# A change to a kernel

A Trainium2 kernel in raw Bass. Each change is traced through the code before it is run; then its result is given, and at the end why.

## The inputs

From the reference program:

~~~python
D_MODEL = 1024
BATCH = 1
SEQ = 128
DEPTH = 2
DEC_BATCH = 1
DEC_SEQ = 512
PAST_LEN = 128
GRID_W = 64
HEAD_DIM = 64
NA_HEADS = 8
NA_WIDTH = NA_HEADS * HEAD_DIM
FNET_GROUPS = 4
FNET_GROUP_DIM = 128
FNET_WIDTH = FNET_GROUPS * FNET_GROUP_DIM
WIN_ROWS = 8
WIN_COLS = 16
D_FF = 2816
N_SUB = 3
N_MOD = 3 * N_SUB
IN_WIDTH = 3 * NA_WIDTH + FNET_WIDTH + 2 * D_MODEL
Q_BLOCK = 128
ATTN_SCALE = HEAD_DIM ** -0.5
ALPHA = (2 * DEPTH) ** 0.25
BETA = (8 * DEPTH) ** -0.25
LN_EPS = 1e-5
NEG_INF = -1e30
kernel_name = 'hybrid_fnet_natten_macaron_deepnorm_step'
_drawn_inputs = setup_inputs
def setup_inputs(seed: int = 0) -> dict:
    key = jax.random.key(seed)
    ks = jax.random.split(key, 20)
    nrm = lambda k_, shape, s: jax.random.normal(k_, shape, jnp.float32) * s
    return {
        'x_prompt': nrm(ks[0], (BATCH, SEQ, D_MODEL), 1.0),
        'x_sample': nrm(ks[1], (DEC_BATCH, DEC_SEQ, D_MODEL), 1.0),
        'cache_k': nrm(ks[2], (DEC_BATCH, DEPTH, NA_HEADS, PAST_LEN, HEAD_DIM), 1.0),
        'cache_v': nrm(ks[3], (DEC_BATCH, DEPTH, NA_HEADS, PAST_LEN, HEAD_DIM), 1.0),
        'c': nrm(ks[4], (DEC_BATCH, D_MODEL), 1.0),
        'c_ctx': nrm(ks[5], (D_MODEL,), 1.0),
        'w_ada': nrm(ks[6], (DEPTH, D_MODEL, N_MOD * D_MODEL), 0.5 * D_MODEL ** -0.5),
        'b_ada': nrm(ks[7], (DEPTH, N_MOD * D_MODEL), 0.01),
        'ln_g': 1.0 + nrm(ks[8], (DEPTH, N_SUB, D_MODEL), 0.01),
        'ln_b': nrm(ks[9], (DEPTH, N_SUB, D_MODEL), 0.01),
        'w_ff1_up': nrm(ks[10], (DEPTH, D_MODEL, 2 * D_FF), D_MODEL ** -0.5),
        'w_ff1_down': nrm(ks[11], (DEPTH, D_FF, D_MODEL), BETA * D_FF ** -0.5),
        'w_in': nrm(ks[12], (DEPTH, D_MODEL, IN_WIDTH), D_MODEL ** -0.5),
        'rpb': nrm(ks[13], (DEPTH, NA_HEADS, 2 * WIN_ROWS - 1, 2 * WIN_COLS - 1), 0.02),
        'w_fourier': nrm(ks[14], (DEPTH, FNET_WIDTH, D_MODEL), BETA * FNET_WIDTH ** -0.5),
        'w_na_out': nrm(ks[15], (DEPTH, NA_WIDTH, D_MODEL), BETA * NA_WIDTH ** -0.5),
        'w_out': nrm(ks[16], (DEPTH, D_MODEL, D_MODEL), BETA * D_MODEL ** -0.5),
        'w_ff2_up': nrm(ks[17], (DEPTH, D_MODEL, 2 * D_FF), D_MODEL ** -0.5),
        'w_ff2_down': nrm(ks[18], (DEPTH, D_FF, D_MODEL), BETA * D_FF ** -0.5),
    }
def setup_inputs(seed=0):
    import zlib
    import numpy as np
    out = dict(_drawn_inputs(seed))
    spreads = {}
    factors = {'cache_k': 8.0, 'cache_v': 8.0, 'b_ada': 4.264, 'rpb': 8.0, 'w_na_out': 3.68}
    for name, (base, spread) in spreads.items():
        noise = np.random.default_rng([zlib.crc32(name.encode()), seed]).standard_normal(out[name].shape)
        drawn = base * np.exp(spread * noise) if base else spread * noise
        out[name] = __import__('jax').numpy.asarray(drawn.astype(out[name].dtype))
    for name, factor in factors.items():
        out[name] = (out[name] * factor).astype(out[name].dtype)
    return out
~~~

## The kernel

This version passes the check below. Parts that the changes do not touch are left out, as marked.

~~~python
import numpy as np
from contextlib import ExitStack
import concourse.bass as bass
import concourse.mybir as mybir
F32 = mybir.dt.float32
F32R = mybir.dt.float32r
BF16 = mybir.dt.bfloat16
ALU = mybir.AluOpType
ACT = mybir.ActivationFunctionType
AX_X = mybir.AxisListType.X
P = 128
D = 1024
KD = D // P
# ... lines 14 to 18 left out
HEADS, HD = 8, 64
NA = HEADS * HD
GRID_W, ROWS = 64, LAT // 64
WIN = 16
ATTN_SCALE = HD ** -0.5
# ... lines 24 to 40 left out
ADA_SUB = 3 * KD
TILES = 92
USES = 199
PIECES = 11
OPERANDS = (("part", 0), ("sum", 0), ("sum", 1), ("part", 1), ("sum", 2), ("sum", 3), ("part", 3))
SEVEN = 16
DOWN_PAIRS = (4, 2)
LATE_PAIRS = 1
BIAS_STEPS = {1: (0,), 2: (1,), 3: (2,), 4: (3,), 6: (4, 5)}
HALFW = LAT // 2
# ... lines 51 to 58 stand in the diff
        self.base, self.n = first, 0
    def at(self, back=0):
        return self.base + (self.n - back)
    def next(self, k=1):
        self.n += k
        return self.at()
def over(eng, trips, steps, body, met):
# ... lines 66 to 78 left out
def build(nc, a):
    ctx = ExitStack()
    with ctx:
        def sb(name, shape, dt=F32):
            return ctx.enter_context(nc.sbuf_tensor(name, shape, dt))
        def sem(name):
            return ctx.enter_context(nc.semaphore(name))
# ... lines 86 to 98 left out
        ident = sb("ident", [P, P])
# ... lines 100 to 105 left out
        mods = [sb(f"mods{s}", [P, 2, ADA_SUB]) for s in range(3)]
# ... lines 107 to 112 left out
        def at(name, off, shape, dt=F32):
            size = 4 * int(np.prod(shape[1:]))
            assert off + size <= zone_bytes, (name, off + size)
            return nc.alloc_sbuf_tensor_at(name, shape, dt, offset=z0 + off)
# ... lines 117 to 134 left out
        def last_cols(h):
            return slice(LAST_CUT * h, T if h else LAST_CUT)
# ... lines 137 to 166 left out
        def kept_block(w, j):
            hi, lo = w
            if lo is None:
# ... lines 170 to 172 left out
        def in_rows(x):
            return x.rearrange("p (a b c) n -> p a b (c n)", a=2, b=4)
        spare_o = [spare("spare_o0", 0, 8192), spare("spare_o1", 16384, 24576)]
        cst = at("cst", 33792, [P, 4, P])
        warm = at("warm", 49152, [P, 1])
        ccol = at("ccol", 49184, [P, KD, 2])
        scol = at("scol", 49248, [P, KD, 2])
# ... lines 180 to 186 stand in the diff
        G = at("G", 19456, [P, 4, TW * ROWS])
        ckT = at("ckT", 25600, [P, 4, P])
        mask = at("mask", 27648, [P, 3, 256])
        stat = at("stat", 30720, [P, 8, 4])
        pr = at("pr", 30848, [P, 4, 384])
        PT = at("PT", 36992, [P, 4, 384])
        PWl = at("PWl", 43136, [P, 2, LAT], F32R)
# ... lines 194 to 202 left out
        Oh = at("Oh", 0, [P, 4, T], F32R)
        Ol = at("Ol", 10240, [P, 4, T], F32R)
        Yh = at("Yh", 20480, [P, 4, T], F32R)
        Yl = at("Yl", 30720, [P, 4, T], F32R)
        Mh = at("Mh", 51200, [P, KD, T], F32R)
        Ml = at("Ml", 71680, [P, KD, T], F32R)
        sig = at("sig", 40960, [P, 4, 2, HT])
# ... lines 210 to 217 stand in the diff
            return psum[:, i % 2, 0:w]
        def turned(i, lo, hi):
            return psum[:, 2 + i % 2, lo:hi]
        def head_out(n, e):
            return psum[HD * e:HD * e + HD, 4 + n % 2, 0:P]
        def heads_out(n):
            return psum[:, 4 + n % 2, 0:P]
        def piece_out(f, w):
            return psum[:, 6 + f % 2, 0:w]
# ... lines 227 to 233 left out
        def query(hh, po, hp, j):
            if hh == 0:
                return qT[po:po + HD, hp, j * P:(j + 1) * P]
            return OT[po:po + HD, 2 + hp, j * P:(j + 1) * P]
# ... lines 238 to 240 left out
        s_cst = sem("const_loaded")
# ... lines 242 to 244 left out
        s_wsplit = sem("w_split")
        s_wstart = sem("w_tile_started")
        s_aload = [sem(f"ada_loaded{s}") for s in range(2)]
        s_adone = sem("ada_chunk_done")
        s_ada0 = [sem(f"first_ada_loaded{k}") for k in range(KD)]
        s_craw = [sem(f"c_loaded{v}") for v in range(2)]
        s_bada = sem("bada_loaded")
# ... lines 252 to 257 stand in the diff
        s_scaled = sem("x_scaled")
        s_init = sem("constants_ready")
        s_full = sem("psum_full")
        s_free = sem("psum_free")
        s_func = sem("function_done")
        s_h = sem("hidden_ready")
        s_dve = sem("vector_step")
        s_mods = sem("mods_ready")
        s_u32 = sem("modulated")
        s_u = sem("u_ready")
# ... lines 268 to 315 left out
        def make(which, **other):
            per = dict(PER_LAYER)
            sems = dict(
                tile=s_wstart, use=s_free, full=s_full, func=s_func, h=s_h, mods=s_mods, u32=s_u32,
                sum=s_sum, added=s_added, sqsum=s_sqsum, var=s_var, std=s_std, u=s_u, mean=s_mean, xc=s_xc, sq=s_sq, xn=s_xn, y=s_y, att=s_att, max=s_max, scl=s_scl,
                sc=s_sc, exp=s_exp, of=s_of, fill=s_fill, fev=s_fev, fhi=s_fhi, pt=s_pt, ptc=s_ptc, o=s_o, mix=s_mix, mrg=s_mrg,
                kv=s_kv, ada=s_adone, dve=s_dve, wraw=s_wload[0], whi=s_whi, wsum=s_wsum,
                ophi=s_ophi, opsplit=s_opsplit, prod=s_prod, snap=s_snap, late=s_late, add=s_add, hsum=s_hsum, hhi=s_hhi,
                tsum=s_tsum, thi=s_thi, tlow=s_tlow)
            first = dict(use=4, tile=1, ada=1, u=2 * KD, u32=2 * KD, mrg=4, add=1) | other
            return {k: Count(sems[k], per[k], first.get(k, 0)) for k in which}
        @block.sync
# ... lines 328 to 335 stand in the diff
                sp.dma_start(X[:, k, :], a["xT"][k]).then_inc(s_x[k], 16)
            def condition(v):
                sp.dma_start(csilu[:, v, :], a["c" if v == 0 else "c_ctx"].partition_broadcast(P)).then_inc(s_craw[v], 16)
            def first_tile(s):
                sp.dma_start(w_raw[:, s, :, :], a["wstream"][s]).then_inc(s_wload[s], 16)
            chunks_of(0)
            condition(0)
            chunks_of(3)
# ... lines 344 to 359 stand in the diff
            for t in range(2, 20):
                sp.wait_ge(s_wsplit, t - 1)
                sp.dma_start(w_raw[:, t % 2, :, :], a["wstream"][t]).then_inc(s_wload[t % 2], 16)
                if t >= 4:
                    c = t - 4
                    first = (QTILE - 1 - c) * ROWS
                    sp.dma_start(a["gath"][:, c * ROWS:(c + 1) * ROWS, :], a["rpb"][:, :, first:first + TW * ROWS])\
                        .then_inc(s_gath, 16)
            with sp.Fori(10, DEPTH * TILES // 2) as j:
                for s in range(2):
                    sp.wait_ge(s_wsplit, j * 2 + (s - 1))
                    sp.dma_start(w_raw[:, s, :, :], a["wstream"][j * 2 + s]).then_inc(s_wload[s], 16)
            for h in range(2):
                for k in range(KD):
                    cols = slice(LAST_CUT * h, T if h else LAST_CUT)
                    sp.wait_ge(s_y, DEPTH * PER_LAYER["y"] - 2 * KD + (h * KD + k + 1))
                    sp.dma_start(a["yT"][k][:, cols], X[:, k, cols]).then_inc(s_out, 16)
            sp.wait_ge(s_out, 16 * 2 * KD)
        @block.tensor
        def _(pe):
# ... lines 380 to 387 left out
            def take(spare=None):
                pe.wait_ge(s_wsplit, tile.at())
                tile.next()
                if spare is not None:
                    return spare
                slot[0] ^= 1
                return w_hi[:, slot[0] ^ 1, :, :], w_lo[:, slot[0] ^ 1, :, :]
            def started(mm, tiles=1):
                mm.then_inc(s_wstart, tiles)
            class Tiles:
                def __init__(self):
                    self.left = 0
                def block(self, n=1):
                    if self.left == 0:
                        self.now = take()
# ... lines 403 to 421 left out
            def stationary(tiles, outs, moving, nk, ready=None):
                for k in range(nk):
                    if ready is not None:
                        ready(k)
                    wh, wl = tiles.block()
                    wh, wl = wh[:, 0, :], wl[:, 0, :]
                    for i, (out, mv) in enumerate(zip(outs, moving)):
                        rh, rl = mv(k)
                        m1 = pe.matmul(out, wh, rh, start=(k == 0), stop=False)
                        tiles.started(m1)
# ... lines 432 to 448 left out
            def down_halves(nk, mh, ml, ready, spares):
                kept = []
                for h in range(2):
                    for pair in range(KD // 2):
# ... lines 453 to 455 left out
                        for b in range(2):
                            n = 2 * pair + b
                            for k in range(nk):
# ... lines 459 to 461 left out
                                if t == len(kept):
                                    kept.append(take(spares[t - 2] if t >= 2 else None))
# ... lines 464 to 501 left out
            def last_down(nk, mh, ml, ready, spares):
                kept = []
                for h in range(2):
                    for pair in range(KD // 2):
# ... lines 506 to 508 left out
                        for b in range(2):
                            n = 2 * pair + b
                            for k in range(nk):
# ... lines 512 to 514 left out
                                if t == len(kept):
                                    kept.append(take(spares[t - 2] if t >= 2 else None))
# ... lines 517 to 534 left out
            def down(nk, mh, ml, n0, n1, tiles, ready=None):
                for n in range(n0, n1):
                    u = next_use()
                    mm = stationary(tiles, [bank(u, h, 0, HT) for h in range(2)],
                                    [half(mh, ml, h) for h in range(2)], nk, ready if n == n0 else None)
                    filled(mm)
            def pairs(trips, tiles_per, uses_per, body, extra=()):
                assert tiles_per % 2 == 0 and uses_per % 4 == 0
                start = use_no[0]
                over(pe, trips, [(tile, tiles_per), (use, uses_per), (C["full"], uses_per)]
                     + list(extra), body, pe_met)
                use_no[0] = start + uses_per * trips
            def u_ready(h, k):
                pe.wait_ge(s_u, C["u"].at() + (h * KD + k + 1))
            def both(tiles, h, per_k):
                us = [next_use() for _ in tiles]
                for k in range(KD):
                    u_ready(h, k)
                    for u, t in zip(us, tiles):
                        for b in range(2):
# ... lines 555 to 558 left out
                            if per_k is not None:
# ... lines 560 to 578 left out
            def first_up():
                tiles = [take(), take()]
                both(tiles, 0, started)
                un = next_use()
                mean_of(un)
                late = [take(spare_f)]
                one(late[0], 0)
                variance_of(un)
                late.append(take(spare_h))
                one(late[1], 0)
                both(tiles, 1, None)
                one(late[0], 1, 2)
# ... lines 591 to 604 stand in the diff
                        wh, wl = [w[:, b * KD + k, :] for w in t]
                        rh, rl = half(Uh, Ul, h)(k)
                        out = bank(u, b, 0, HT)
                        m1 = pe.matmul(out, wh, rh, start=(k == 0), stop=False)
                        if (t, h, b, k) == (tiles[0], 0, 0, 0):
                            started(m1)
                        pe.matmul(out, wh, rl, start=False, stop=False)
# ... lines 612 to 625 stand in the diff
                one(late, 0, 2)
                one(late, 1)
                late = take(spare_h)
                one(late, 0, 1)
                one(late, 1)
                C["u"].next(2 * KD)
            def seven_products(i):
# ... lines 633 to 664 left out
            def ffn(pending, last=False):
# ... lines 666 to 669 left out
                for group, size in enumerate(GROUPS):
                    def up(i):
                        tiles = Tiles()
                        for m in range(2):
                            pair = tiles.block(16)
                            for h in range(2):
                                u = next_use()
                                for b in range(2):
                                    for k in range(KD):
# ... lines 679 to 682 left out
                                        tiles.started(m1)
# ... lines 684 to 705 left out
            def attention(hh):
# ... lines 707 to 711 left out
                for n in range(STEPS + 2):
                    if n < STEPS:
# ... lines 714 to 722 left out
                        if j < QB:
                            for e in range(2):
                                po = HD * e
                                pe.matmul(scores(e, 256), query(hh, po, hp, j),
                                          kT[po:po + HD, hp, KEY0[j] * ROWS:KEY0[j] * ROWS + 256], start=True, stop=True)
                            for e in range(2):
                                po = HD * e
                                pe.matmul(psum[:, e, 256:384], query(hh, po, hp, j),
                                          ckT[po:po + HD, 2 * hh + hp, :], start=True, stop=True).then_inc(s_sc, 1)
                        else:
                            for e in range(2):
                                po = HD * e
                                pe.matmul(scores(e, P), query(hh, po, hp, QB), kT[po:po + HD, hp, LAT:T],
                                          start=True, stop=True).then_inc(s_sc, 1)
                        C["sc"].next(2)
                    if n >= 2:
# ... lines 739 to 745 left out
                        for t, v in enumerate(vt):
                            for e, b in enumerate(units(n - 2)):
                                h = UNIT[b][0]
                                mm = pe.matmul(head_out(n, e), V[:, v, h * HD:(h + 1) * HD],
# ... lines 750 to 753 left out
                    if 1 <= n <= STEPS:
                        if n == 1:
                            pair_evacuated(1)
                        for b in units(n - 1):
                            pe.wait_ge(s_scl, C["scl"].next())
                            for t in range(width(b) // P):
                                mm = pe.transpose(turned(b, t * P, (t + 1) * P), pr[:, b % 4, t * P:(t + 1) * P],
                                                  ident[:, :])
# ... lines 762 to 800 left out
            def later_query(h, low_ready, begun=0, between=None):
                u = next_use()
                rh, rl = [[x[:, k, h * HT:(h + 1) * HT] for k in range(KD)] for x in (Uh, Ul)]
                for b in range(2):
                    for k in range(KD):
# ... lines 806 to 812 left out
                        if between is not None and (b, k) == (0, 3):
# ... lines 814 to 821 left out
            def fourier_pieces():
# ... lines 823 to 848 left out
                def channel_piece(f, g):
                    out = piece_out(f, LAT)
                    for c, cols in ((0, slice(0, HALFW)), (1, slice(HALFW, LAT))):
# ... lines 852 to 854 left out
                def context_channels(f):
                    ch, cl = [c[:, 2:4, :] for c in (cst_h, cst_l)]
                    for g in range(2):
                        fh, fl = [x[:, 4, g * P:(g + 1) * P] for x in (Fh, Fl)]
                        mm = products(psum[:, 6 + f % 2, 256 * g:256 * g + 256], (fh, fl), (ch, cl), True, True)
                    return mm
                def context_tokens(f, stored):
                    pe.wait_ge(s_fev, stored + f)
                    products(psum[:, 6 + f % 2, 256:258], (cst_h[:, 0, :], cst_l[:, 0, :]),
# ... lines 864 to 873 left out
                    if f in (7, 8):
                        return channel_piece(f, f - 7)
                    if f == 9:
                        return context_channels(f)
                    return context_tokens(f, stored)
                return piece
# ... lines 880 to 886 stand in the diff
                mean_of(un)
                v_tile = take(spare_v)
                first_values(v_tile)
                query_tile = tile.at()
                tile.next()
                pe.wait_ge(s_whi, query_tile)
                later_query(0, lambda: pe.wait_ge(s_wsplit, query_tile), between=lambda: variance_of(un))
                both(tiles, 1, None)
# ... lines 895 to 899 left out
                tiles = Tiles()
                for m in range(2):
                    u = next_use()
                    filled(stationary(tiles, [bank(u, h, 0, HT) for h in range(2)],
                                      [half(Uh, Ul, h) for h in range(2)], KD))
                attention_stored()
                v_tile = take()
# ... lines 907 to 911 left out
                def gates(i):
                    tiles = Tiles()
                    for pair in range(2):
                        for m in range(2):
                            blk = tiles.block(16)
                            for h in range(2):
# ... lines 918 to 921 left out
                                for b in range(2):
                                    for k in range(KD):
# ... lines 924 to 927 left out
                                        tiles.started(m1)
# ... lines 929 to 931 left out
                        blk = tiles.block(16)
                        if pair == 0:
                            pe.wait_ge(s_mix, C["mix"].at())
                        for m in range(2):
                            for h in range(2):
                                u = next_use()
                                for b, src in enumerate(((Yh, Yl), (Oh, Ol))):
                                    for k in range(4):
# ... lines 940 to 943 left out
                                        tiles.started(m1)
# ... lines 945 to 961 left out
        def _(act):
            C = make("use full func mods u32 u xc sq added var std xn y att max exp pt ptc o of fill fhi mrg ada kv wraw whi wsum prod snap late add hsum tsum".split())
            use = C["use"]
            w_slot, raw_slot = [0], [0]
            def round_tile(back=0, spare=None):
                r = raw_slot[0]
                raw_slot[0] ^= 1
                if r == 0:
                    C["wraw"].next(16)
                act.wait_ge(s_wload[r], C["wraw"].at())
                C["whi"].next()
                act.wait_ge(s_wstart, C["whi"].at(back))
                if spare is None:
                    hi = w_hi[:, w_slot[0], :, :]
                    w_slot[0] ^= 1
                else:
                    hi = spare[0][:, :, :]
                act.activation(hi, w_raw[:, r, :, :], ACT.Copy).then_inc(s_whi, 1)
            op_raw = [0]
            def round_operand(j):
# ... lines 982 to 991 left out
                act.activation(two_rows(operand(w_hi, j, w_slot[0])), operand_source(op_raw[0], j), ACT.Copy)\
# ... lines 993 to 1001 left out
            def copy_product(n, bank_):
                act.activation(snaps[:, n, :], bank_, ACT.Copy).then_inc(s_snap, 1)
                C["snap"].next()
            def seven_products(at, prepare):
# ... lines 1006 to 1036 left out
                for h in (1, 0):
                    act.wait_ge(s_hsum, C["hsum"].next())
                    act.activation(Hh[:, at, h * HT:(h + 1) * HT], hf[:, h, :], ACT.Copy)\
# ... lines 1040 to 1043 left out
            def seven_run(size):
                other_operands()
                def next_tile(j):
                    if j == 3:
                        round_tile()
                for e in range(size):
                    seven_products(e, round_operand if e < size - 1 else next_tile)
            def round_token_sums(k):
                act.wait_ge(s_tsum, C["tsum"].next(6))
                act.activation(token_split(Th, k), snaps[:, :, :], ACT.Copy).then_inc(s_thi, 1)
            def down_tiles_of_six():
                round_tile()
                ada_pair()
                round_token_sums(2)
                round_tile()
# ... lines 1059 to 1061 left out
            def down_tiles(pairs):
                for i in range(2):
                    round_tile()
                    ada_pair()
                    ada_pair()
                    if i == 0:
                        round_tile()
# ... lines 1069 to 1107 left out
            def last_sublayer(l, s, spares, late):
                round_tile()
                act.wait_ge(s_free, use.at())
                for i, spare in enumerate(spares):
                    round_tile(1 + i, spare)
# ... lines 1113 to 1117 left out
                act.wait_ge(s_mods, C["mods"].next())
# ... lines 1119 to 1137 left out
            def finish(l, s, h, between=None):
                for k in range(KD):
                    act.wait_ge(s_xn, C["xn"].next())
                    C["u32"].next()
                    if (l, s) != (DEPTH - 1, 2):
                        act.wait_ge(s_u, C["u"].at() + (KD if h else k - 3))
# ... lines 1144 to 1156 left out
            def last_products(l, s, spares, more, late):
                round_tile()
                act.wait_ge(s_free, use.at())
                for i, spare in enumerate(spares):
                    round_tile(1 + i, spare)
# ... lines 1162 to 1166 left out
                if more:
                    round_tile(len(spares))
                act.wait_ge(s_mods, C["mods"].next())
                finish(l, s, 0, {0: [lambda: round_tile(len(spares))]} if more else None)
# ... lines 1171 to 1184 left out
            def first_up(l, s):
                prev = (l, s - 1) if s else (l - 1, 2)
                round_tile(1, spare_f)
                round_tile(2, spare_h)
# ... lines 1189 to 1195 left out
                round_tile(1)
# ... lines 1197 to 1200 left out
            def opening():
                def first_input(h, k):
# ... lines 1203 to 1205 left out
                    act.wait_ge(s_first, first_mods_ready(h, k))
                    if h == 0 and k >= 4:
                        act.wait_ge(s_u, i - 7)
                    for lo, hi, v in SEGS[h]:
                        q = act.activation(u32_opening(h, k)[:, lo - h * HT:hi - h * HT], X[:, k, lo:hi],
                                           ACT.Identity, bias=mods[0][:, v, k:k + 1],
                                           scale=mods[0][:, v, KD + k:KD + k + 1])
                    q.then_inc(s_u32, 1)
                    act.wait_ge(s_u32, i + 1)
                    act.activation(Uh[:, k, h * HT:(h + 1) * HT], u32_opening(h, k), ACT.Copy).then_inc(s_fu, 1)
                def scale_block(k):
# ... lines 1217 to 1222 stand in the diff
                act.activation(scol[:, :, :], ccol[:, :, :], ACT.Silu).then_inc(s_scol, 1)
# ... lines 1224 to 1236 stand in the diff
                    gate_half()
                round_tile(2, spare_h)
                load_ada(FIRST_ADA, 0)
                gate_half()
                round_tile(1)
                scale_block(0)
                gate_half()
# ... lines 1244 to 1250 left out
            def ffn(l, s):
# ... lines 1252 to 1255 left out
                for group, size in enumerate(GROUPS):
                    if group == 0:
                        round_tile()
# ... lines 1259 to 1262 left out
                        round_tile()
# ... lines 1264 to 1278 left out
            def attention(hh, after_first):
                for n in range(STEPS + 2):
# ... lines 1281 to 1291 left out
                    if 1 <= n <= STEPS:
                        for b in units(n - 1):
# ... lines 1294 to 1297 left out
                            act.activation(PT[:, b % 4, 0:w], turned(b, 0, w), ACT.Copy).then_inc(s_ptc, 1)
                            C["ptc"].next()
                    if n >= 2:
                        h, j = UNIT[2 * n - 4]
                        act.wait_ge(s_o, C["o"].at(-(n - 1)))
                        act.activation(OT[:, 2 * hh + h // 2, j * P:(j + 1) * P], heads_out(n), ACT.Copy).then_inc(s_of, 1)
                        C["of"].next()
                    if n in (1, 5):
                        round_tile()
                C["o"].next(STEPS)
                use_no[0] += -use_no[0] % 4
            def round_piece(f):
# ... lines 1310 to 1318 left out
                act.activation(hi, src, ACT.Copy).then_inc(s_fhi, 1)
                C["fhi"].next()
            def value_copies(t, paired=False):
# ... lines 1322 to 1324 left out
                if t < 3:
                    i = act.activation(V[0:64, 4 + t, :], bank(use_no[0], b, 0, 256, 64, 128), ACT.Copy)
                if 0 < t < 4:
                    i = act.activation(V[64:128, 3 + t, :], bank(use_no[0], b, 0, 256, 0, 64), ACT.Copy)
# ... lines 1329 to 1345 left out
            def mixing(l):
                round_tile(1, spare_v)
                round_tile(2, (query_hi, None))
# ... lines 1349 to 1356 left out
                round_tile()
# ... lines 1358 to 1362 left out
                round_tile()
# ... lines 1364 to 1368 left out
                round_tile()
# ... lines 1370 to 1374 left out
                def gates(i):
                    for pair in range(2):
                        for m in range(2):
                            round_tile()
# ... lines 1379 to 1391 left out
                        round_tile()
# ... lines 1393 to 1406 left out
        def _(dve):
            C = make("use full func h mods u32 u mean sum sq sqsum added std xc xn att kv max sc exp scl of fhi fill fev pt o mix mrg ada dve whi ophi opsplit wsum prod snap late add hsum hhi tsum thi tlow".split())
# ... lines 1409 to 1411 left out
            def low_tile(spare=None):
                r = raw_slot[0]
                raw_slot[0] ^= 1
                if spare is None:
                    hi, lo = w_hi[:, w_slot[0], :, :], w_lo[:, w_slot[0], :, :]
                    w_slot[0] ^= 1
                elif spare[1] is not None:
                    hi, lo = [w[:, :, :] for w in spare]
                dve.wait_ge(s_whi, C["whi"].next())
                if spare is not None and spare[1] is None:
# ... lines 1422 to 1453 left out
            def token_sums(k):
# ... lines 1455 to 1457 left out
                def done(out, a, b, op, after=None):
                    if after is not None:
# ... lines 1460 to 1462 left out
                dve.wait_ge(s_u, C["u"].at())
# ... lines 1464 to 1503 left out
            def finish_mods(m, q, ln=None):
# ... lines 1505 to 1508 left out
                if ln is not None:
# ... lines 1510 to 1515 left out
                mark(i, "mods")
                dve.wait_ge(s_mods, C["mods"].at())
            def split_u(h, k):
                dve.wait_ge(s_u32, C["u32"].next())
                cols = slice(h * HT, (h + 1) * HT)
# ... lines 1521 to 1586 left out
            def last_products(l, s, next_q, spares, more, places, late=()):
# ... lines 1588 to 1590 left out
                for pair in range(KD // 2):
                    add_pair(mods[s], 0, pair)
# ... lines 1593 to 1596 left out
                    if pair == 2:
                        finish_mods(mods[nxt], next_q, l * (3 * KD) + s * KD)
                centre(use_no[0] + 1, 0)
                add_pair(mods[s], 1, 0)
                between = {k: [lambda pair=pair: add_pair(mods[s], 1, pair)] for pair, k in zip((1, 2), places)}
# ... lines 1602 to 1604 left out
                add_pair(mods[s], 1, 3)
# ... lines 1606 to 1681 left out
            def last_sublayer(l, s, next_q, spares, late):
                m = mods[s]
                dve.wait_ge(s_free, use.at())
                low_tile()
                for pair in range(KD // 2):
# ... lines 1687 to 1691 left out
                    if pair == 2:
                        finish_mods(mods[(s + 1) % 3], next_q, l * (3 * KD) + s * KD)
# ... lines 1694 to 1794 left out
            def first_up(chunks):
# ... lines 1796 to 1802 left out
                evacuate(3, 0)
                evacuate(0, 1)
                evacuate(1, 1)
                low_tile()
                chunks(0)(0)
                evacuate(2, 1)
# ... lines 1809 to 1820 stand in the diff
                        cols = slice(h * HT, (h + 1) * HT)
                        dve.wait_ge(s_fu, 2 * k + h + 1)
                        dve.tensor_tensor(Ul[:, k, cols], u32_opening(h, k), Uh[:, k, cols].bitcast(F32),
                                          ALU.subtract).then_inc(s_u, 1)
                dve.wait_ge(s_bada, 16)
                dve.tensor_scalar(lnm[:, 0, 0, :], bada[:, KD:2 * KD], 1.0, None, ALU.add).then_inc(s_init, 1)
                dve.wait_ge(s_init, 2)
                taken = [0]
                def condition_sums(v, k):
                    if v == 0:
                        dve.wait_ge(s_ada0[k], 32)
                    for j in range(2):
                        if taken[0]:
                            dve.wait_ge(s_first, taken[0])
                        start_at = (bada[:, k:k + 1], lnm[:, 0, 0, k:k + 1])[j]
                        dve.tensor_tensor_reduce(junk[:, :], first_w[2 * k + j], csilu[:, v, :], 1.0, start_at,
                                                 ALU.mult, ALU.add, mods[0][:, v, j * KD + k:j * KD + k + 1])\
                            .then_inc(s_first, 1)
                        taken[0] += 1
                for v in range(2):
                    dve.wait_ge(s_csilu, v + 1)
                    condition_sums(v, 3)
# ... lines 1843 to 1854 stand in the diff
                    condition_sums(1, k)
                    if k < KD - 1:
                        first_low(2 * k - 7)
                first_low(KD - 1)
                dve.wait_ge(s_first, taken[0])
                dve.sem_inc(s_adone, 1)
# ... lines 1861 to 1864 left out
                low_tile(spare_h)
                evacuate(1, 1)
                evacuate(2, 0)
                low_tile()
                chunks(0)(0)
                evacuate(2, 1)
# ... lines 1871 to 1877 stand in the diff
                dve.wait_ge(s_init, 3)
                dve.tensor_tensor(cst_l[:, :, :], cst[:, :, :], cst_h[:, :, :].bitcast(F32), ALU.subtract)\
                    .then_inc(s_init, 1)
                n = (DEPTH * 3 - 1) * KD
                dve.tensor_scalar(lng[:, 0:n], lng[:, 0:n], ALPHA, None, ALU.mult)
                dve.tensor_scalar(lnb[:, 0:n], lnb[:, 0:n], ALPHA, None, ALU.mult).then_inc(s_init, 1)
                dve.wait_ge(s_init, 5)
                dve.wait_ge(s_scaled, KD)
            def ffn(l, s):
                nxt = (s + 1) % 3
                base = C["ada"].n - l * (3 * ADA_SUB)
                def chunks(first):
                    target, col = (mods[s], 2 * KD + first) if first < KD else (mods[nxt], first - KD)
# ... lines 1891 to 1899 left out
                for group, size in enumerate(GROUPS):
# ... lines 1901 to 1916 left out
                    if group == 0:
                        down_of_six(mods[s], next_pair, lambda: finish_gate(
                            mods[s], l * (3 * ADA_SUB) + (s * ADA_SUB + 2 * KD), 0.5))
                    if group == 1:
                        down_loop(mods[s], next_pair, DOWN_PAIRS)
# ... lines 1922 to 1976 left out
            def store_piece(hh, f):
# ... lines 1978 to 1987 left out
                else:
                    dve.tensor_copy(y32[:, 2 * hh:2 * hh + 2, 4], psum[:, 6 + f % 2, 256:258])
# ... lines 1990 to 2005 left out
            def rows(dst, h, scale):
# ... lines 2007 to 2034 left out
            def mixing(l):
                def gate_pair(m):
                    ada_pair(mods[1], 2 * KD + 2 * m, loads(l, C["ada"].n - l * (3 * ADA_SUB), 0))
                low_tile(spare_v)
                for m, dst in enumerate((qT, kT)):
                    rows(dst, 0, -ATTN_SCALE if m == 0 else 1.0)
# ... lines 2041 to 2044 left out
                for m, dst in enumerate((qT, kT)):
                    rows(dst, 1, -ATTN_SCALE if m == 0 else 1.0)
# ... lines 2047 to 2075 left out
                def gates(i):
                    for pair in range(2):
                        for e in range(4):
# ... lines 2079 to 2086 left out
                            if e % 2 == 0:
                                c = pair * 4 + e
                                ada_pair(mods[2], i * 8 + c, loads(l, base + c, i * 4))
# ... lines 2090 to 2103 left out
                start = use_no[0]
                over(dve, 2, [(use, 16), (C["full"], 16), (C["func"], 8), (C["mrg"], 8), (C["ada"], 8),
                              (C["dve"], 16 + 12), (C["whi"], 6)], gates, dve_met)
                use_no[0] = start + 32
                finish_gate(mods[1], l * (3 * ADA_SUB) + (ADA_SUB + 2 * KD), 1.0)
                last_products(l, 1, l * (3 * ADA_SUB) + 2 * ADA_SUB, spare_o, True, (0, 5))
            dve.drain().then_inc(s_free, 4)
            dve.sem_inc(s_add, 1)
            dve.sem_inc(s_mrg, 4)
            dve.memset(ones[:, :], 1.0 / D)
            dve.memset(epsc[:, :], LN_EPS).then_inc(s_init, 1)
            for l in range(DEPTH):
                ffn(l, 0)
                mixing(l)
                ffn(l, 2)
            C["dve"].next(2 * KD + 1)
            check_counts(C.values())
NORMS = 3 * 2 * KD
UNITS = HEADS * (QB + 1)
PER_LAYER = dict(
    tile=TILES, use=USES, full=USES - 6 - 4 * SEVEN, func=112, h=88, mods=3, u32=NORMS, u=NORMS, mean=6, sum=6, sqsum=6,
# ... lines 2125 to 2130 left out
def weight_stream(w):
# ... lines 2132 to 2135 left out
    wave = wave.astype(np.float32).reshape(4, P, LAT).transpose(1, 0, 2).reshape(P, 16, P)
    tiles = []
    def blocks(bs):
        for i in range(0, len(bs), 16):
            tiles.append(np.stack(bs[i:i + 16], axis=1))
# ... lines 2141 to 2147 left out
    def columns(wi, lo):
        tiles.append(wi[:, lo:lo + 256].reshape(KD, P, 256).transpose(1, 0, 2).reshape(P, 16, P))
    for l in range(DEPTH):
        ffn(w["w_ff1_up"][l], w["w_ff1_down"][l])
        wi = w["w_in"][l]
        for hh in range(2):
# ... lines 2154 to 2159 left out
            tiles.append(wave)
# ... lines 2161 to 2167 left out
    assert len(tiles) == DEPTH * TILES
    return np.stack(tiles)
def window_masks():
# ... lines 2171 to 2177 left out
    return out.reshape(P, 3, WCOLS * ROWS)
def bias_rows(rpb):
    wide = np.pad(rpb.reshape(DEPTH * HEADS, 2 * ROWS - 1, 2 * WIN - 1), ((0, 0), (0, 0), (16, 17)))
    rows = [wide[:, ROWS - 1 - r:2 * ROWS - 1 - r].transpose(0, 2, 1) for r in range(ROWS)]
    return np.ascontiguousarray(np.stack(rows, axis=1)).reshape(DEPTH * HEADS, ROWS, -1)
def small_waves():
    ang = 2 * np.pi / P * (np.outer(np.arange(P), np.arange(P)) % P)
    return np.stack([np.cos(ang), -np.sin(ang), np.cos(ang) / P, np.sin(ang) / P], axis=1).astype(np.float32)
OUTS = {"yT": (KD, P, T), "new_k": (2 * DEPTH, P, 2, P), "new_v": (2 * DEPTH, P, 256)}
def arrays_of(x):
    lat = x["x_sample"][0].reshape(ROWS, GRID_W, D).transpose(1, 0, 2).reshape(LAT, D)
    tokens = np.concatenate([lat, x["x_prompt"][0]], axis=0)
    ck = x["cache_k"][0].reshape(DEPTH, 4, 2, P, HD).transpose(0, 2, 4, 1, 3).reshape(DEPTH, P, 4, P)
# ... lines 2191 to 2197 stand in the diff
        "c": x["c"][0], "c_ctx": x["c_ctx"],
        "ccol": np.ascontiguousarray(np.stack([x["c"][0], x["c_ctx"]]).reshape(2, KD, P).transpose(2, 1, 0)),
        "ada_first": np.ascontiguousarray(ada_first),
        "wstream": weight_stream(x),
        "ada": np.concatenate([ada, np.zeros((FIRST_ADA + 1, P, D), np.float32)]),
        "bada": np.ascontiguousarray(np.concatenate([bada, np.zeros((ADA_SUB, P), np.float32)]).T),
        "lng": np.ascontiguousarray(x["ln_g"].reshape(DEPTH * 3 * KD, P).T),
        "lnb": np.ascontiguousarray(x["ln_b"].reshape(DEPTH * 3 * KD, P).T),
        "rpb": bias_rows(x["rpb"]),
        "ck": np.ascontiguousarray(ck), "cv": np.ascontiguousarray(cv),
        "dft_small": small_waves(), "eye": np.eye(P, dtype=np.float32), "mask": window_masks(),
# ... lines 2209 to 2216 left out
def outputs_of(r):
    y = np.asarray(r["yT"]).reshape(D, T).T
    y_s = y[:LAT].reshape(GRID_W, ROWS, D).transpose(1, 0, 2).reshape(1, LAT, D)
    y_p = y[LAT:].reshape(1, CTX, D)
    nk = np.asarray(r["new_k"]).reshape(DEPTH, 2, 2, HD, 2, P).transpose(0, 1, 4, 2, 5, 3)
    nv = np.asarray(r["new_v"]).reshape(DEPTH, 2, P, 4, HD).transpose(0, 1, 3, 2, 4)
    shape = (1, DEPTH, HEADS, P, HD)
    return tuple(np.ascontiguousarray(v) for v in (y_p, y_s, nk.reshape(shape), nv.reshape(shape)))
# ... lines 2225 to 2233 left out
~~~

## The check

Each version is built for the chip and then run in the instruction-level simulator with its race detector on. The run must end, and the outputs must be finite and agree with the reference within bounds. A version can fail by a data race, a semaphore race, a deadlock, NaN or inf, wrong values, a read of memory that it has not written, or a refusal by the build. The simulator fills memory that was never written with NaN and refuses most reads of bytes that still belong to an earlier tile.

## Change 1, to the kernel above

~~~diff
--- before.py
+++ after.py
@@ -51,8 +51,8 @@
 FREQS = [0, 1, 2, 3] + list(range(8, 260))
 FIRST_ADA = 2 * KD
 EARLY = 4
-ON_PE = 3
-MODS_READY = ((5, 5), (6, 6), (11, 11), (2, 4), (8, 10), (13, 15), (17, 19), (21, 23))
+PE_BLOCKS = (0, 1, 2, 4)
+MODS_READY = ((5, 5), (6, 6), (7, 7), (2, 4), (8, 8), (10, 12), (14, 16), (18, 20))
 class Count:
     def __init__(self, sem, per_layer, first=0):
         self.sem, self.per_layer, self.first = sem, per_layer, first
@@ -180,7 +180,8 @@
         first_w = [at(f"first_w{i}", off, [P, D])[:, :] for i, off in enumerate(
             (21504, 25600, 29696, 40960, 45056, *range(51200, 92160, 4096)))]
         first_w.append(ada_w[:, 1, :])
-        first_row = [w.rearrange("p (k n) -> p k n", k=KD) for w in first_w[0:2 * ON_PE]]
+        first_row = [w.rearrange("p (k n) -> p k n", k=KD) for w in first_w]
+        mod_row = at("mod_row", 5120, [P, len(PE_BLOCKS), 2 * P])
         qT = at("qT", 0, [P, 2, T])
         kT = at("kT", 5120, [P, 2, T])
         V = at("V", 10240, [P, 9, 256])
@@ -210,8 +211,12 @@
         psum = ctx.enter_context(nc.psum_tensor("psum", [P, 8, 512], F32))
         def bank(u, b, lo, hi, p0=0, p1=P):
             return psum[p0:p1, 2 * (u % 4) + b, lo:hi]
-        def first_mods(k):
-            return psum[:, 4 + k, 0:4]
+        def first_mods(i):
+            return psum[:, 6 + i % 2, 4 * i:4 * i + 4]
+        def mod_sums(i, g, j=None):
+            c = 2 * P * (i % 2)
+            return psum[HD * g:HD * g + 2, 2 + i // 2, c:c + 2 * P] if j is None else \
+                psum[HD * g:HD * g + 2, 2 + i // 2, c + P * j:c + P * j + P]
         def first_mods_ready(h, k):
             return MODS_READY[k][h]
         def scores(i, w):
@@ -252,6 +257,9 @@
         s_csilu = sem("csilu_done")
         s_ccol = sem("c_columns_loaded")
         s_scol = sem("c_columns_silu")
+        s_eye = sem("identity_loaded")
+        s_frow = sem("first_mod_rows_summed")
+        s_fcopy = sem("first_mod_rows_copied")
         s_fsum = sem("first_mods_summed")
         s_first = sem("first_mods")
         s_fu = sem("first_u_rounded")
@@ -328,8 +336,9 @@
         def _(sp):
             def chunks_of(k):
                 for j in range(2):
-                    if k < ON_PE:
-                        sp.dma_start(first_row[2 * k + j], a["ada_first"][j * ON_PE + k]).then_inc(s_ada0[k], 16)
+                    if k in PE_BLOCKS:
+                        i = j * len(PE_BLOCKS) + PE_BLOCKS.index(k)
+                        sp.dma_start(first_row[2 * k + j], a["ada_first"][i]).then_inc(s_ada0[k], 16)
                     else:
                         sp.dma_start(first_w[2 * k + j], a["ada"][j * KD + k]).then_inc(s_ada0[k], 16)
             def x_block(k):
@@ -344,16 +353,16 @@
             chunks_of(1)
             condition(1)
             first_tile(0)
+            x_block(0)
+            chunks_of(2)
             chunks_of(4)
-            chunks_of(2)
-            x_block(0)
+            x_block(1)
             first_tile(1)
-            for k in range(1, 5):
+            for k in range(2, 5):
                 x_block(k)
             for k in range(5, KD):
                 chunks_of(k)
                 x_block(k)
-            sp.dma_start(ident[:, :], a["eye"]).then_inc(s_cst, 16)
             sp.dma_start(lng[:, :], a["lng"]).then_inc(s_cst, 16)
             sp.dma_start(lnb[:, :], a["lnb"]).then_inc(s_cst, 16)
             sp.dma_start(cst[:, :, :], a["dft_small"]).then_inc(s_cst, 16)
@@ -591,14 +600,26 @@
                 one(late[1], 1, 1)
                 C["u"].next(2 * KD)
             def opening():
-                def mods_of(k):
+                def sum_rows(i):
+                    k = PE_BLOCKS[i]
                     pe.wait_ge(s_ada0[k], 32)
-                    if k == 0:
+                    if i == 0:
                         pe.wait_ge(s_scol, 1)
                     for j in range(2):
-                        for c in range(KD):
-                            mm = pe.matmul(first_mods(k)[:, 2 * j:2 * j + 2], first_row[2 * k + j][:, c, :], scol[:, c, :],
-                                           start=(c == 0), stop=(c == KD - 1))
+                        for r in range(KD // 2):
+                            for g in range(2):
+                                mm = pe.matmul(mod_sums(i, g, j), scol[:, 2 * r + g, :], first_row[2 * k + j][:, 2 * r + g, :],
+                                               start=(r == 0), stop=(r == KD // 2 - 1))
+                    mm.then_inc(s_frow, 1)
+                def turn_rows(i):
+                    if i == 0:
+                        pe.wait_ge(s_eye, 16)
+                    pe.wait_ge(s_fcopy, i + 1)
+                    for j in range(2):
+                        for g in range(2):
+                            rows = slice(HD * g, HD * g + 2)
+                            mm = pe.matmul(first_mods(i)[:, 2 * j:2 * j + 2], mod_row[rows, i, j * P:(j + 1) * P],
+                                           ident[rows, rows], start=(g == 0), stop=(g == 1))
                     mm.then_inc(s_fsum, 1)
                 def block_products(t, u, h, k):
                     for b in range(2):
@@ -612,14 +633,28 @@
                         mm = pe.matmul(out, wl, rh, start=False, stop=(k == KD - 1))
                     if k == KD - 1:
                         filled(mm)
-                for k in range(ON_PE):
-                    mods_of(k)
-                tiles = [take(), take()]
+                def u_made(h, k):
+                    pe.wait_ge(s_u, C["u"].at() + (2 * k + h + 1))
+                def first_products(t, k):
+                    for h in range(2):
+                        u_made(h, k)
+                        block_products(tiles[t], us[2 * h + t], h, k)
+                for i in range(3):
+                    sum_rows(i)
+                    turn_rows(i)
+                tiles = [take()]
                 us = [next_use() for _ in range(4)]
-                pe.wait_ge(s_first, MODS_READY[ON_PE - 1][0])
-                for k in range(KD):
+                first_products(0, 0)
+                sum_rows(3)
+                first_products(0, 1)
+                turn_rows(3)
+                tiles.append(take())
+                pe.wait_ge(s_first, MODS_READY[PE_BLOCKS[3]][0])
+                first_products(1, 0)
+                first_products(1, 1)
+                for k in range(2, KD):
                     for h in range(2):
-                        pe.wait_ge(s_u, C["u"].at() + (2 * k + h + 1))
+                        u_made(h, k)
                         for t in range(2):
                             block_products(tiles[t], us[2 * h + t], h, k)
                 late = take(spare_f)
@@ -880,7 +915,7 @@
             def mixing(first):
                 if first:
                     pe.wait_ge(s_init, 4)
-                    pe.wait_ge(s_cst, 64)
+                    pe.wait_ge(s_cst, 48)
                 tiles = [take(), take()]
                 both(tiles, 0, started)
                 un = next_use()
@@ -1217,6 +1252,7 @@
                     act.activation(X[:, k, :], X[:, k, :], ACT.Copy, scale=ALPHA).then_inc(s_scaled, 1)
                 act.dma_start(ccol[:, :, :], a["ccol"]).then_inc(s_ccol, 16)
                 act.dma_start(bada[:, :], a["bada"]).then_inc(s_bada, 16)
+                act.dma_start(ident[:, :], a["eye"]).then_inc(s_eye, 16)
                 act.wait_ge(s_init, 1)
                 act.activation(warm[:, :], epsc[:, :], ACT.Silu)
                 act.wait_ge(s_ccol, 16)
@@ -1224,13 +1260,23 @@
                 def condition(v):
                     act.wait_ge(s_craw[v], 16)
                     act.activation(csilu[:, v, :], csilu[:, v, :], ACT.Silu).then_inc(s_csilu, 1)
+                def copy_rows(i):
+                    act.wait_ge(s_frow, i + 1)
+                    act.activation(mod_row[0:2, i, :], mod_sums(i, 0), ACT.Copy)
+                    act.activation(mod_row[HD:HD + 2, i, :], mod_sums(i, 1), ACT.Copy).then_inc(s_fcopy, 1)
                 condition(0)
+                copy_rows(0)
                 condition(1)
+                copy_rows(1)
                 round_tile()
-                round_tile(1)
                 for k in range(KD):
                     for h in range(2):
                         first_input(h, k)
+                    if k == 0:
+                        copy_rows(2)
+                    if k == 1:
+                        round_tile(1)
+                        copy_rows(3)
                     if k == KD - 2:
                         round_tile(2, spare_f)
                 for _ in range(3):
@@ -1809,12 +1855,13 @@
                 evacuate(3, 1)
                 chunks(2)(0)
             def opening(chunks):
-                def first_mod(k):
-                    dve.wait_ge(s_fsum, k + 1)
+                def first_mod(i):
+                    k = PE_BLOCKS[i]
+                    dve.wait_ge(s_fsum, i + 1)
                     for j in range(2):
-                        i = dve.tensor_scalar(mods[0][:, :, j * KD + k], first_mods(k)[:, 2 * j:2 * j + 2],
+                        q = dve.tensor_scalar(mods[0][:, :, j * KD + k], first_mods(i)[:, 2 * j:2 * j + 2],
                                               (bada[:, k:k + 1], lnm[:, 0, 0, k:k + 1])[j], None, ALU.add)
-                    i.then_inc(s_first, 1)
+                    q.then_inc(s_first, 1)
                     taken[0] += 1
                 def first_low(k):
                     for h in range(2):
@@ -1843,12 +1890,11 @@
                 first_mod(0)
                 low_tile()
                 first_mod(1)
-                condition_sums(0, 4)
-                condition_sums(1, 4)
+                first_low(0)
+                first_mod(2)
+                first_low(1)
                 low_tile()
-                first_mod(2)
-                first_low(0)
-                first_low(1)
+                first_mod(3)
                 for k in range(5, KD):
                     condition_sums(0, k)
                     first_low(2 * k - 8)
@@ -1871,7 +1917,7 @@
                 evacuate(3, 0)
                 evacuate(3, 1)
                 chunks(2)(0)
-                dve.wait_ge(s_cst, 64)
+                dve.wait_ge(s_cst, 48)
                 dve.tensor_copy(cst_h[:, :, :], cst[:, :, :])
                 dve.tensor_copy(lng0[:, :], lng[:, :])
                 dve.tensor_copy(lnb0[:, :], lnb[:, :]).then_inc(s_init, 1)
@@ -2191,7 +2237,7 @@
     cv = x["cache_v"][0].reshape(DEPTH, 2, 4, P, HD).transpose(0, 1, 3, 2, 4).reshape(2 * DEPTH, P, 256)
     ada = x["w_ada"].transpose(0, 2, 1).reshape(DEPTH * 3 * ADA_SUB, P, D)
     ada_first = x["w_ada"][0][:, 0:FIRST_ADA * P].reshape(KD, P, FIRST_ADA, P).transpose(2, 1, 0, 3)
-    ada_first = ada_first.reshape(2, KD, P, KD, P)[:, 0:ON_PE].reshape(2 * ON_PE, P, KD, P)
+    ada_first = ada_first.reshape(2, KD, P, KD, P)[:, list(PE_BLOCKS)].reshape(2 * len(PE_BLOCKS), P, KD, P)
     bada = x["b_ada"].reshape(DEPTH * 3 * ADA_SUB, P)
     return {
         "xT": np.ascontiguousarray(tokens.T).reshape(KD, P, T),
~~~

### Trace

1. Hunks in order.
   - `ON_PE` becomes `PE_BLOCKS = (0, 1, 2, 4)`, with a new `MODS_READY`.
   - `first_row` now covers all of `first_w`. `mod_row` is new at offset 5120, [128, 4, 256], 4096 bytes.
   - `first_mods(i)` moves to banks 6 and 7. `mod_sums` is new in banks 2 and 3, on rows 0-1 and 64-65.
   - `s_eye`, `s_frow` and `s_fcopy` are new.
   - SP loads `ada_first` by list index, reorders loads and drops `ident`.
   - PE `opening` gets `sum_rows`, `turn_rows` and `first_products`. `mixing` waits for `s_cst` 48.
   - ACT loads `ident`, gains `copy_rows` and moves `round_tile(1)`.
   - DVE `first_mod(i)` is reordered and waits for `s_cst` 48. The host slice of `ada_first` follows the list.

2. Does `MODS_READY` fit the order on DVE? `condition_sums(0, 3)` and `condition_sums(1, 3)` bring `s_first` to 2 and 4. `first_mod(0)`, `(1)`, `(2)` and `(3)` give 5, 6, 7, 8. Then k=5 gives 10 and 12, k=6 gives 14 and 16, k=7 gives 18 and 20. The table reads 5, 6, 7, (2, 4), 8, (10, 12), (14, 16), (18, 20), so every entry agrees.

3. Host index. `[:, list(PE_BLOCKS)]` gives (2, 4, P, KD, P), flattened to 8. SP uses `i = j * len(PE_BLOCKS) + PE_BLOCKS.index(k)`: k=4, j=1 gives 7, the last. The row `first_row[..][:, c, :]` holds input features c*128+p against outputs n, and `scol[:, c, :]` holds the same features. The even c go to g=0 and the odd to g=1; together they sum all eight.

4. `s_cst` carried four loads (64). With `ident` gone, `lng`, `lnb` and `cst` leave 48, and both printed waits changed. The new PE read of `ident` waits `pe.wait_ge(s_eye, 16)` at i=0, and later PE transposes follow it on the same queue.

5. Could the engines deadlock?
   - ACT makes `scol` before `condition(0)`, then `copy_rows(0)` needs `s_frow` 1, which PE reaches from `s_ada0[0]` and `s_scol`. PE `turn_rows(0)` needs `s_fcopy` 1, and `sum_rows(1)` follows. `copy_rows(1)` is met, then comes `round_tile()`, and `first_input(.,0)` needs `s_first` 5.
   - DVE reaches 5 from `s_csilu` 2 and `s_fsum` 1. Its first `low_tile()` needs the first `round_tile()`, and `first_low(0)` needs ACT's k=0. `copy_rows(2)` follows ACT's k=0 and needs `s_frow` 3, available once PE has finished `turn_rows(1)`.
   - Middle: `first_low(1)` needs ACT k=1, which needs `s_first` 6. The second `low_tile()` needs `round_tile(1)` after k=1. `copy_rows(3)` needs `s_frow` 4, which follows `first_products(0, 0)`, needing `s_u` 2 and the first tile split. PE then needs `s_u` 4 from `first_low(1)`, runs `turn_rows(3)`, and DVE gives 8.
   - Last: ACT k=7 needs 20, reached from DVE's k=7 sums, whose `first_low(6)` needs ACT k=6. No cycle appears.

6. PSUM banks between engines. `us` are four uses, so t=0 has banks 0, 1 and 4, 5, and t=1 has 2, 3 and 6, 7. `sum_rows(3)` writes bank 3 while t=0 groups are open elsewhere, so no `start` flag clears them. ACT reads bank 2 for i=0 before `turn_rows(0)` passes `s_fcopy` 1, so `sum_rows(1)` in bank 2 follows that read. `turn_rows(2)` writes bank 6 after `copy_rows(2)`, which follows ACT's wait for `s_first` 5, so DVE has read `first_mods(0)`. `turn_rows(3)` in bank 7 likewise follows `s_first` 6. The t=1 products wait for `s_first` 8, which covers every earlier reader of banks 2, 3, 6 and 7.

7. Accumulation in `sum_rows`. The two interleaved groups of one j lie on rows 0-1 and 64-65, in quadrants 0 and 2. The Trainium skill's PSUM page states that the zero region is a bank times the written quadrants, so neither `start` clears the other. j=1 starts only after j=0 is complete, and clearing bits leaves data. Both use K=128, so they span one full row range and differ only in column tile, which that page allows.

8. `turn_rows` is different. `rows = slice(HD * g, HD * g + 2)` is partitions 0-1 for g=0 and 64-65 for g=1, for both `mod_row[rows, i, ...]` and `ident[rows, rows]`. Each is a K=2 matmul, in row group 0 and row group 2. Both write `first_mods(i)[:, 2 * j:2 * j + 2]`, all 128 partitions of bank 6 + i%2, at the same two columns, `start=(g == 0), stop=(g == 1)`.
   Does anything order them? They are neighbours on the PE queue with no wait between. The TensorE page says matmuls in different row groups run concurrently, starting about 4 ns apart. The PSUM page says different row tiles cannot access one bank at the same time and that software must order them, with silently wrong sums at one or two columns per matmul. Two columns is the width here.
   Does queue order excuse it? Queue order is enough inside one row tile, and here the operands' start partitions differ. Within one j, g=0 is followed by g=1; then j=1, g=0 follows g=1 in the same bank too. This happens at i=0 to 3, on every run. By contrast, the visible attention lines send row halves `po` 0 and 64 to banks `e`.

9. Remaining places. `mod_row` rows 0-1 and 64-65 are the only ones read, and both `copy_rows` writes precede the `s_fcopy` increment on the in-order ACT queue. What else lies at 5120 to 9216 during the opening is in omitted lines. `round_tile(1)` waits the same `s_wstart` value from its new place, as the tile count is unchanged. Operands of two partitions starting at 0 and 64 are at legal tile starts.

10. Weighing: counts, banks across engines and waits hold. What does not hold is the pair of row-tile matmuls into one bank in `turn_rows`, unordered on every trip. It is the first place where the rules are broken, a PSUM bank conflict between two PE writes. The uncertainty is whether the detector treats PE's own queue order as enough. The forecast is a data race of the bank-conflict kind.

Verdict before the run: it fails with a data race (chance of passing: 42 in 100).

### Result

The version failed with a data race.

~~~text
PsumBankConflict: PSUM bank conflict (core 0): PE WRITE(psum) and the earlier PE WRITE(psum) both use PSUM bank 6, partitions 0-31, and nothing orders them: the earlier instruction is PE instruction #17 and engine PE is only synchronized with PE instructions through #16. PSUM collision: two Tensor Engine matmuls from different row tiles (stationary operands at SBUF partitions 0 and 64, tiling mode 32x128) write the same PSUM bank quadrant (partitions 0-127 and 0-127) without ordering. The PE array runs different row tiles of one tiling mode concurrently; on trn2 this is NRT error 1004 (PSUM_COLLISION) at 4 or more fp32 columns per matmul and silently wrong sums at 1-2 columns.
Prior Instruction I-297 :  PE Matmult wait:S[first_mod_rows_copied]>=1 out=[dt.float32@psum_set+3072:[[4096, 128], [1, 2]]] in=[dt.float32@ident_set:[[128, 2], [1, 2]], dt.float32@mod_row_103_set:[[1024, 2], [1, 128]]] start_tensor_calc=True stop_tensor_calc=False tile_size=(32, 128) tile_position=(0, 0) 
Current Instruction I-298 :  PE Matmult out=[dt.float32@psum_set+3072:[[4096, 128], [1, 2]]] in=[dt.float32@ident_set+8256:[[128, 2], [1, 2]], dt.float32@mod_row_103_set+65536:[[1024, 2], [1, 128]]] start_tensor_calc=False stop_tensor_calc=True tile_size=(32, 128) tile_position=(64, 0) 
~~~

## Trying a fix

Step 8 found this: I-297 and I-298 are the `g=0` and `g=1` matmuls of `turn_rows(0)`, row tiles 0 and 64, both in bank 6. The repair must put both operands in one row tile; crossing partitions in `copy_rows` needs no extra semaphore.

~~~diff
--- before.py
+++ after.py
@@ -618,7 +618,7 @@
                     for j in range(2):
                         for g in range(2):
-                            rows = slice(HD * g, HD * g + 2)
-                            mm = pe.matmul(first_mods(i)[:, 2 * j:2 * j + 2], mod_row[rows, i, j * P:(j + 1) * P],
-                                           ident[rows, rows], start=(g == 0), stop=(g == 1))
+                            mm = pe.matmul(first_mods(i)[:, 2 * j:2 * j + 2],
+                                           mod_row[0:2, 2 * (i % 2) + g, j * P:(j + 1) * P],
+                                           ident[0:2, 0:2], start=(g == 0), stop=(g == 1))
                     mm.then_inc(s_fsum, 1)
                 def block_products(t, u, h, k):
@@ -1263,6 +1263,6 @@
                 def copy_rows(i):
                     act.wait_ge(s_frow, i + 1)
-                    act.activation(mod_row[0:2, i, :], mod_sums(i, 0), ACT.Copy)
-                    act.activation(mod_row[HD:HD + 2, i, :], mod_sums(i, 1), ACT.Copy).then_inc(s_fcopy, 1)
+                    act.activation(mod_row[0:2, 2 * (i % 2), :], mod_sums(i, 0), ACT.Copy)
+                    act.activation(mod_row[0:2, 2 * (i % 2) + 1, :], mod_sums(i, 1), ACT.Copy).then_inc(s_fcopy, 1)
                 condition(0)
                 copy_rows(0)
~~~

Every turning matmul now reads partitions 0-1, so queue order suffices. The four slots of `mod_row` keep its size. Slots return at i=2 and i=3, after ACT has waited for `s_first` 5 and 6, hence after `turn_rows(0)` and `turn_rows(1)`. Copying from PSUM partitions 64-65 to SBUF 0-1 follows the pattern of `value_copies`. The remaining risk is a hidden fault, likely what else uses bytes 5120 to 9216, and does not outweigh the cure. Chance of passing: 80 in 100.

The patched version passed the check.

The check passed, which confirms that one row tile removes the conflict and that the four reused `mod_row` slots hold; the patched version was not run on a chip. The patch cures the fault and keeps the change's row sums. The try says that the repair must use one row tile, which is too strict: a wait on the completion of each turning matmul before the next one from the other row tile would also have ordered them. The guess that omitted lines might share bytes 5120 to 9216 met no fault. Neither hunk was run alone. No other printed place needs mending.

## Why change 1 failed

The rule that decides the case stands in the Trainium skill's PSUM page and in the message alike: different row tiles of one tiling mode may not write one bank quadrant at once, and software must order them. Before the change, `mods_of` used full-partition operands, so all its matmuls spanned one row range and issue order was enough.

A chip would be harmed: at two columns the page gives silently wrong sums.

The trace in hindsight. Step 8 decided it. Recounted: `MODS_READY` ends at 20; `sum_rows` uses bank 2 for i=0, 1 and bank 3 for i=2, 3; `turn_rows` alternates banks 6 and 7; `mod_row` is 4096 bytes. The doubt in step 10, whether queue order counts as enough, is settled: across row tiles of one tiling mode in one bank quadrant it does not. Step 9 left open what else lies at `mod_row`'s bytes, as those lines are left out. Steps 5 to 7 cover orders this failing run did not finish; the patched version, which keeps them and also leans on the waits for `s_first` 5 and 6 to reuse the slots, met no fault in the simulator, which settles nothing for the chip.

To carry over. When a change adds matmuls with fewer than 128 contraction rows, compare the start partitions of their stationary operands: two different row tiles of one tiling mode that write the same 32-partition quadrant of one PSUM bank need ordering beyond their place on the PE queue, even inside one accumulation group.
